# A change to a kernel

A Trainium2 kernel in Tile. Each change is traced through the code before it is run; then its result is given, and at the end why.

## The inputs

From the reference program:

~~~python
D_MODEL = 1024
BATCH = 1
SEQ = 128
DEPTH = 1
DEC_BATCH = 1
DEC_SEQ = 1024
PAST_LEN = 128
GRID_W = 64
POS_THETA = 10000.0
EPS = 1e-6
N_MOD = 6
A_GROUPS = 4
A_GROUP_DIM = 128
A_WIDTH = A_GROUPS * A_GROUP_DIM
CHUNK_MLP = 128
H_B = 4
DK = 128
DV = 128
QK_WIDTH = H_B * DK
V_WIDTH = H_B * DV
CHUNK_REC = 32
IN_SPLITS = (A_WIDTH, A_WIDTH, QK_WIDTH, QK_WIDTH, QK_WIDTH, V_WIDTH, V_WIDTH, D_MODEL, D_MODEL)
IN_WIDTH = A_WIDTH * 2 + QK_WIDTH * 3 + V_WIDTH * 2 + D_MODEL * 2
PEER_HEADS = 8
N_KEYS = 128
N_EXPERTS = N_KEYS * N_KEYS
PEER_TOPK = 16
PEER_QHALF = 128
PEER_QDIM = 2 * PEER_QHALF
PEER_BLOCK = 128
kernel_name = "hybrid_gmlp_hgrn2_peer_diffusion_step"
_first_inputs = setup_inputs
_narrow_inputs = setup_inputs
~~~

The reference program's inputs, by name, type and shape:

~~~text
x_prompt: float32 [1, 128, 1024]
x_sample: float32 [1, 1024, 1024]
state_hgrn: float32 [1, 1, 2, 4, 128, 128]
c: float32 [1, 1024]
c_ctx: float32 [1024]
w_ada: float32 [1, 1024, 6144]
b_ada: float32 [1, 6144]
norm1_g: float32 [1, 1024]
w_in: float32 [1, 1024, 5632]
sgu_norm_g: float32 [1, 512]
w_spatial: float32 [1, 4, 128, 128]
b_spatial: float32 [1, 4, 128]
hgrn_lb: float32 [2, 2, 512]
hgrn_norm_g: float32 [1, 4, 128]
w_proj_a: float32 [1, 512, 1024]
w_proj_b: float32 [1, 512, 1024]
w_out: float32 [1, 1024, 1024]
norm2_g: float32 [1, 1024]
peer_w_q: float32 [1, 1024, 2048]
peer_sub_keys: float32 [1, 8, 2, 128, 128]
peer_u: float32 [1, 16384, 1024]
peer_v: float32 [1, 16384, 1024]
final_norm_g: float32 [1024]
~~~

## The kernel

This version passes the check below. Parts that the changes do not touch are left out, as marked.

~~~python
from collections import deque
from contextlib import ExitStack
import numpy as np
import concourse.bass as bass
import concourse.tile as tile
from concourse import mybir
from concourse._compat import with_exitstack
F32 = mybir.dt.float32
F32R = mybir.dt.float32r
F16 = mybir.dt.float16
U8 = mybir.dt.uint8
U32 = mybir.dt.uint32
I32 = mybir.dt.int32
AF = mybir.ActivationFunctionType
OP = mybir.AluOpType
AX = mybir.AxisListType
D = 1024
NT = 9
NS = 8
EPS = 1e-6
CF = {}
NGR = 4
RATE = (2, 2, 1, 3, 7)
OFFS = [0, 16, 24, 29, 33, 36, 38, 40] + list(range(42, 50))
LENS = [16, 8, 5, 4, 3, 2, 2, 2] + [1] * 8
NC_ = 50
TB = 32
OT = 8
GI = 4
U_ZI, U_HG, U_GR = 0, 4, 16
GATHER = [0, 1, 2, 3]
DENSE = [5, 6, 7, 8, 4]
ND = len(DENSE)
TD = 128 * ND
RES = 3
ROT = ND - RES
@with_exitstack
def hybrid_kernel(ctx, tc, x_all, pos, c2t, w_ada, b_ada, wst, wspt, bsp, lbraw, vecs, fng, skt, state,
                  ut, urow, vrow, masks, ident_d, small, y_p, y_s, ns):
    nc = tc.nc
    V, A, P, G = nc.vector, nc.scalar, nc.tensor, nc.gpsimd
    consts = ctx.enter_context(tc.tile_pool(name="consts", bufs=1, side="left"))
    dram = ctx.enter_context(tc.tile_pool(name="dram", bufs=1, space=bass.MemoryType.DRAM))
    psum = ctx.enter_context(tc.tile_pool(name="psum", bufs=1, space=bass.MemoryType.PSUM))
    def pmm(name="pmm"):
        return psum.tile([128, 512], F32, name=name, tag="mm", bufs=6)
    def ptp(name="ptp"):
        return psum.tile([128, 512], F32, name=name, tag="tp", bufs=2)
    xs_d = dram.tile([NT, 128, D], F32, name="xs_d")
    x1_d = dram.tile([NT, 128, D], F32, name="x1_d")
    gate_d = dram.tile([4, D], F32, name="gate_d")
    G_d = dram.tile([TD // TB, 128, 128, TB], F32, name="G_d")
    hT_d = dram.tile([2, 128, 8, 512], F32, name="hT_d")
    h2T_d = dram.tile([2, 128, 8, TD], F32, name="h2T_d")
    mg_d = [dram.tile([2, 128, 8, 512], F32, name=f"mg_d{g}") for g in range(2)]
    o_d = dram.tile([NT, 128, 512], F32, name="o_d")
    h2r_d = dram.tile([NT, 128, D], F32, name="h2r_d")
    ident = consts.tile([128, 128], F32, name="ident")
    nc.sync.dma_start(ident, ident_d)
    nhalf = consts.tile([128, 16], F32, name="nhalf")
    V.memset(nhalf, -0.5)
    vec = consts.tile([128, 24], F32, name="vec")
    nc.sync.dma_start(vec, vecs)
    modT = consts.tile([128, 4, 8, 2], F32, name="modT")
    aT = consts.tile([128, 2, 8, 2], F32, name="aT")
    oss = consts.tile([128, NT, 4], F32, name="oss")
    hgh = consts.tile([128, 4], F32, name="hgh")
    V.tensor_scalar(hgh, vec[:, 20:24], 0.5, None, op0=OP.mult)
    lb = consts.tile([128, 3, 8], F32, name="lb")
    def rstd_of(pool, ss, n, k=1):
        r = pool.tile([128, k], F32, name="rstd", tag=f"rstd{k}", bufs=4)
        G.tensor_scalar(r, ss, 1.0 / n, EPS, op0=OP.mult, op1=OP.add)
        G.tensor_tensor(r, r, nhalf[:, 0:k], op=OP.pow)
        return r
    def split(src, H, L):
        A.activation(H, src, AF.Copy)
        V.tensor_tensor(out=L, in0=src, in1=H.bitcast(F32), op=OP.subtract)
    def mmx(ps, a, b, first, last):
        if len(a) == 1:
            P.matmul(ps, a[0], b[0], start=first, stop=last)
        else:
            P.matmul(ps, a[0], b[0], start=first, stop=False)
            P.matmul(ps, a[0], b[1], start=False, stop=False)
            P.matmul(ps, a[1], b[0], start=False, stop=last)
    def cut(parts, *ix):
        return [p[ix] for p in parts]
    def rap(t, off, dims):
        a = t[:]
        return bass.AP(tensor=a.tensor, offset=a.offset + off, ap=[list(a.ap[0])] + dims)
    ph1 = ExitStack()
    wp = ph1.enter_context(tc.tile_pool(name="wp", bufs=2, side="right"))
    def load_unit(src):
        raw = wp.tile([128, 1024], F32, name="wraw", bufs=3)
        nc.sync.dma_start(raw, src)
        return raw
    choose_q, gather_q = deque(), deque()
    def advance(q, n):
        while q and n > 0:
            try:
                next(q[0])
                n -= 1
            except StopIteration:
                q.popleft()
    rate = {"choose": 0, "gather": 0}
    def unit(u, native=False):
        advance(choose_q, rate["choose"])
        advance(gather_q, rate["gather"])
        raw = load_unit(wst[u])
        if native:
            return [raw]
        H = wp.tile([128, 1024], F32R, name="wH", bufs=2)
        L = wp.tile([128, 1024], F32R, name="wL", bufs=2)
        split(raw, H, L)
        return [H, L]
    p0 = ph1.enter_context(tc.tile_pool(name="p0", bufs=1, side="right"))
    c2 = p0.tile([128, 8, 2], F32, name="c2")
    nc.sync.dma_start(c2, c2t)
    cth = p0.tile([128, 8, 2], F32, name="cth")
    A.activation(cth, c2, AF.Tanh, scale=0.5)
    sc2 = p0.tile([128, 8, 2], F32, name="sc2")
    V.scalar_tensor_tensor(sc2, cth, 1.0, c2, op0=OP.add, op1=OP.mult)
    V.tensor_scalar(sc2, sc2, 0.5, None, op0=OP.mult)
    kinds = {0: ("T", 0), 1: ("T", 1), 2: ("G", 0), 3: ("T", 2), 4: ("T", 3), 5: ("G", 1)}
    def ada(m):
        for half in range(2):
# ... lines 126 to 133 left out
            bt = p0.tile([2, 512], F32, name="bt", bufs=1)
# ... lines 135 to 150 left out
    def norm_T(pool, xn, which, cnd, parts, back=None, to_dram=None):
        n = len(xn)
        T = n * 128
        for k in range(8):
# ... lines 155 to 159 left out
            else:
                full = pool.tile([128, 512], F32, name="full", tag="h512", bufs=CF['h512'])
            A.activation(full[:, 0:T], pt[:, 0:T], AF.Identity, scale=aT[:, which, k, cnd:cnd + 1],
                         bias=modT[:, 2 * which, k, cnd:cnd + 1])
            if to_dram is not None:
                z2 = [pool.tile([128, 512], F32R, name="z" + z, bufs=2) for z in "HL"]
# ... lines 166 to 172 left out
    def norm_rows(pool, x):
        ss = pool.tile([128, 1], F32, name="ss", bufs=4)
        sqj = pool.tile([128, D], F16, name="sqj", tag="sqj", bufs=1)
        A.activation(sqj, x, AF.Square, accum_out=ss)
        r = rstd_of(pool, ss, D)
        A.activation(x, x, AF.Copy, scale=r)
        return x
    def norm1(pool, tiles, parts, to_dram=None):
        xn = []
        for t in tiles:
            x = pool.tile([128, D], F32, name="x", tag="row4", bufs=CF['row4'])
            nc.sync.dma_start(x, x_all[t])
            if t > 0:
                pe = pool.tile([128, D], F32, name="pe", bufs=2)
                nc.sync.dma_start(pe, pos[t - 1])
                V.tensor_tensor(out=x, in0=x, in1=pe, op=OP.add)
                nc.sync.dma_start(xs_d[t], x)
            xn.append(norm_rows(pool, x))
        norm_T(pool, xn, 0, 0 if tiles[0] == 0 else 1, parts, to_dram=to_dram)
    def proj_rows(u0, opd, n, evac, native, half=None):
        ps = [pmm("prow") for _ in range(n)]
        for u in range(4):
            w = unit(u0 + u, native)
            o = [opd(2 * u), opd(2 * u + 1)]
            for i in range(n):
                for kk in range(2):
                    k = 2 * u + kk
                    mmx(ps[i], cut(o[kk], slice(None), slice(i * 128, (i + 1) * 128)),
                        cut(w, slice(None), slice(kk * 512, (kk + 1) * 512)), k == 0, k == 7)
        for i in range(n):
            evac(i, ps[i])
    def projT(ps, w, opd, nk=8, w0=0):
        for k in range(nk):
            mmx(ps, cut(w, slice(None), slice((w0 + k) * 128, (w0 + k + 1) * 128)), opd(k), k == 0, k == nk - 1)
    def hgrn(pool, blocks, proj, vsrc, states):
        NB = len(blocks)
        NTOK = NB * 128
        K2 = pool.tile([128, 2, NTOK], F32, name="K2")
        Q2 = pool.tile([128, 2, NTOK], F32, name="Q2")
        F2 = pool.tile([128, 2, NTOK], F32, name="F2")
        q = pool.tile([128, NTOK], F32, name="q")
        T2 = pool.tile([128, 2, NTOK // 2], F32, name="T2")
        for j in range(3):
            def ev(ps, s, h, j=j):
                if j == 0:
                    A.activation(q[:, s], ps, AF.Copy)
                else:
                    d = j - 1
                    ix = d * 4 + h
                    A.activation(F2[:, d, s], ps, AF.Tanh, scale=0.5)
                    V.tensor_scalar(F2[:, d, s], F2[:, d, s], lb[:, 1, ix:ix + 1], lb[:, 2, ix:ix + 1],
                                    op0=OP.mult, op1=OP.add)
                    V.tensor_scalar(K2[:, d, s], F2[:, d, s], -1.0, 1.0, op0=OP.mult, op1=OP.add)
                    V.tensor_tensor(out=Q2[:, 1 - d, s], in0=q[:, s], in1=F2[:, d, s], op=OP.mult)
            proj(j, ev)
        sets = [(b, min(4, NB - b)) for b in range(0, NB, 4)]
        ST = pool.tile([128, NB, 128], F32, name="ST", bufs=1)
# ... lines 230 to 239 left out
        for lev in range(7):
            w = 1 << lev
            Kc = pool.tile([128, NTOK], F32, name="Kc", bufs=1)
# ... lines 243 to 269 left out
        S = None
        if states is not None:
            h = blocks[0][1]
            S = [pool.tile([128, NB, 128], F32, name=f"S{d}") for d in range(2)]
            nc.sync.dma_start(S[0][:, 0, :], state[0, h])
            nc.sync.dma_start(S[1][:, NB - 1, :], state[1, h])
        for d in range(2):
# ... lines 277 to 280 left out
            for b0 in range(0, len(order), 4):
# ... lines 282 to 286 left out
                kn = pool.tile([128, 512], F32, name="kn", tag="kn", bufs=2)
# ... lines 288 to 292 left out
                if S is None:
                    sn = pool.tile([128, 512], F32, name="kn", tag="kn", bufs=2)
                    A.activation(sn[:, :n * 128], pu[:, :n * 128], AF.Copy)
                    for i, b in enumerate(ts4):
                        nc.sync.dma_start(ns[d, blocks[b][1]], sn[:, i * 128:(i + 1) * 128])
                else:
                    for i, b in enumerate(ts4):
                        V.scalar_tensor_tensor(S[d][:, b + 1 - 2 * d, :], S[d][:, b, :],
                                               F2[:, d, T128 + b:T128 + b + 1], pu[:, i * 128:(i + 1) * 128],
                                               op0=OP.mult, op1=OP.add)
        for b0, n in sets:
            po = ptp("po")
            for i in range(n):
                b = b0 + i
                o = po[:, i * 128:(i + 1) * 128]
                ts = slice(b * 128, (b + 1) * 128)
                P.matmul(o, ST[:, b, :], vsrc(*blocks[b]), start=True, stop=(S is None))
                if S is not None:
                    P.matmul(o, Q2[:, 1, ts], S[0][:, b, :], start=False, stop=False)
                    P.matmul(o, Q2[:, 0, ts], S[1][:, b, :], start=False, stop=True)
            osb = pool.tile([128, 512], F32, name="kn", tag="kn", bufs=2)
            A.activation(osb[:, :n * 128], po[:, :n * 128], AF.Copy)
            for i in range(n):
                t, h = blocks[b0 + i]
                sqj = pool.tile([128, 128], F16, name="osq", bufs=1)
                A.activation(sqj, osb[:, i * 128:(i + 1) * 128], AF.Square, accum_out=oss[:, t, h:h + 1])
                nc.sync.dma_start(o_d[t][:, h * 128:(h + 1) * 128], osb[:, i * 128:(i + 1) * 128])
    C = {}
    def top16(gp, s, v_, i_, n):
        V.max(v_[:, 0:8], s)
        V.max_index(i_[:, 0:8], v_[:, 0:8], s)
        m = gp.tile([128, 128], F32, name="mrep", bufs=2)
        V.match_replace(m[:, :n], v_[:, 0:8], s, -3.0e38)
        V.max(v_[:, 8:16], m[:, :n])
        V.max_index(i_[:, 8:16], v_[:, 8:16], m[:, :n])
    def combine(gp, t, tv, ti):
        cand = gp.tile([128, 8, NC_], F32, name="cand", bufs=1)
# ... lines 330 to 333 left out
        V.tensor_tensor(out=cand[:, :, 42:50], in0=tv[:, :, 0, 8:16],
                        in1=tv[:, :, 1, 0:1].to_broadcast([128, 8, 8]), op=OP.add)
        cv = gp.tile([128, 8, 16], F32, name="cv", bufs=1)
        cp = gp.tile([128, 8, 16], U32, name="cp", bufs=1)
        for h in range(8):
            if h % 2 == 0:
                yield
            top16(gp, cand[:, h, :], cv[:, h, :], cp[:, h, :], NC_)
        yield
        itf = gp.tile([128, 8, 2, 16], F16, name="itf", bufs=1)
        V.tensor_copy(itf, ti)
        pf = gp.tile([128, 8, 16], F16, name="pf", bufs=1)
        V.tensor_copy(pf, cp)
        res = gp.tile([128, 3, 128], F32, name="res", bufs=1)
        r3 = lambda x: x.rearrange("p (a b) -> p a b", a=8)
        cp8 = gp.tile([128, 2, 8, 16, 16], F16, name="cp8", tag="c8", bufs=1)
        cmp_, prod = cp8[:, 0], cp8[:, 1]
        SH = [128, 8, 16, 16]
        hk = lambda x: x[:, :, None, :].to_broadcast(SH)
        lp = lambda x: x[:, :, :, None].to_broadcast(SH)
        cst = lambda x: x[:, None].to_broadcast(SH)
        def tree(dst):
            for n in (8, 4, 2):
                V.tensor_tensor(out=prod[:, :, 0:n, :], in0=prod[:, :, 0:n, :], in1=prod[:, :, n:2 * n, :],
                                op=OP.add)
            V.tensor_tensor(out=dst, in0=prod[:, :, 0, :], in1=prod[:, :, 1, :], op=OP.add)
        V.tensor_tensor(out=cmp_, in0=hk(pf), in1=cst(C["coff"]), op=OP.is_ge)
        di = gp.tile([128, 8, 16], F16, name="di", bufs=1)
        V.tensor_tensor(out=di[:, :, 0:15], in0=itf[:, :, 0, 1:16], in1=itf[:, :, 0, 0:15], op=OP.subtract)
        V.memset(di[:, :, 15:16], 0.0)
        V.tensor_tensor(out=prod, in0=cmp_, in1=lp(di), op=OP.mult)
        yield
        tree(r3(res[:, 0]))
        V.tensor_tensor(out=r3(res[:, 0]), in0=r3(res[:, 0]),
                        in1=itf[:, :, 0, 0:1].to_broadcast([128, 8, 16]), op=OP.add)
        yield
        V.tensor_tensor(out=prod, in0=cmp_, in1=cst(C["clen"]), op=OP.mult)
        ro = gp.tile([128, 8, 16], F16, name="ro", bufs=1)
        tree(ro)
        V.tensor_tensor(out=pf, in0=pf, in1=ro, op=OP.subtract)
        yield
        V.tensor_tensor(out=cmp_, in0=hk(pf), in1=cst(C["cj"]), op=OP.is_equal)
        V.tensor_tensor(out=prod, in0=cmp_, in1=lp(itf[:, :, 1, :]), op=OP.mult)
        yield
        tree(r3(res[:, 1]))
        ex = gp.tile([128, 8, 16], F32, name="ex", bufs=1)
        V.tensor_tensor(out=ex, in0=cv, in1=cv[:, :, 0:1].to_broadcast([128, 8, 16]), op=OP.subtract)
        A.activation(ex, ex, AF.Exp)
        sm = gp.tile([128, 8], F32, name="sm", bufs=1)
        V.tensor_reduce(out=sm, in_=ex, axis=AX.X, op=OP.add)
        V.reciprocal(sm, sm)
        V.tensor_tensor(out=r3(res[:, 2]), in0=ex, in1=sm[:, :, None].to_broadcast([128, 8, 16]), op=OP.mult)
        yield
        if t in GATHER:
            ga = gat.tile([128, 128], F32, name=f"ga{t}")
            V.tensor_copy(ga, res[:, 2])
            ix = gat.tile([128, 128], I32, name=f"ix{t}")
            V.scalar_tensor_tensor(ix, res[:, 0], 128.0, res[:, 1], op0=OP.mult, op1=OP.add)
            gather_q.append(gather(t, ga, ix))
        else:
            pt = ptp("pidx")
            for a in range(3):
                P.transpose(pt[:, a * 128:(a + 1) * 128], res[:, a, :], ident)
            rt = gp.tile([128, 4, 128], F16, name="rt", bufs=4)
            V.tensor_copy(rt[:, 0:2].rearrange("p a b -> p (a b)"), pt[:, 0:256])
            gs = gp.tile([128, 128], F32, name="gs", bufs=1)
            V.tensor_scalar(gs, pt[:, 256:384], 16384.0, None, op0=OP.mult)
            V.tensor_copy(rt[:, 2], gs)
            V.tensor_tensor(out=rt[:, 3], in0=gs, in1=rt[:, 2], op=OP.subtract)
            choose_q.append(build_G(gp, DENSE.index(t), rt))
    def build_G(gp, i, rt):
        SH = [128, 128, OT]
        tk = lambda x: x[:, None, :].to_broadcast(SH)
        for b in range(128 // TB):
            Gs = [gp.tile([128, 64, TB], F32, name="Gs", tag="b8", bufs=4) for _ in range(2)]
            for q8 in range(TB // OT):
                oh = gp.tile([128, 4, 128, OT], F16, name="oh", tag="c8", bufs=1)
                t8 = slice(b * TB + q8 * OT, b * TB + (q8 + 1) * OT)
                yield
                V.tensor_tensor(out=oh[:, 0], in0=C["iota8"], in1=tk(rt[:, 1, t8]), op=OP.is_equal)
                V.tensor_tensor(out=oh[:, 1], in0=C["iota8"], in1=tk(rt[:, 0, t8]), op=OP.is_equal)
                V.tensor_tensor(out=oh[:, 2], in0=oh[:, 1], in1=tk(rt[:, 2, t8]), op=OP.mult)
                V.tensor_tensor(out=oh[:, 3], in0=oh[:, 1], in1=tk(rt[:, 3, t8]), op=OP.mult)
                for q4 in range(OT // 4):
                    pg = ptp("pG")
                    for tt in range(4):
                        for a in range(2):
                            P.matmul(pg[:, tt * 128:(tt + 1) * 128], oh[:, 0, :, q4 * 4 + tt],
                                     oh[:, 2 + a, :, q4 * 4 + tt], start=(a == 0), stop=(a == 1))
                    c = q8 * OT + q4 * 4
                    for z in range(2):
                        A.activation(Gs[z][:, :, c:c + 4].rearrange("p i t -> p t i"),
                                     pg.rearrange("p (t i) -> p t i", t=4)[:, :, z * 64:(z + 1) * 64],
                                     AF.Copy, scale=1.0 / 16384)
            for z in range(2):
                nc.sync.dma_start(G_d[i * (128 // TB) + b][:, z * 64:(z + 1) * 64, :], Gs[z])
    def group(gp, tiles, hpar, mgd, native):
        n = len(tiles)
        T = n * 128
        cnd = 0 if tiles[0] == 0 else 1
        opd_h = lambda k: cut(hpar, slice(None), k, slice(0, T))
        def h512(name):
            return gp.tile([128, 512], F32, name=name, tag="h512", bufs=CF['h512'])
        def newy(name):
            if native:
                return [gp.tile([128, 4, 128], F32, name=name, tag="y4", bufs=2)]
            return [gp.tile([128, 4, 512], F32R, name=name + z, tag="b8", bufs=4) for z in "HL"]
        def dest(parts, c):
            return parts[0][:, c, :] if native else h512("full")[:, 0:T]
        def finish(full, parts, c):
            if not native:
                split(full, parts[0][:, c, :], parts[1][:, c, :])
        orst = rstd_of(gp, oss[:, tiles[0]:tiles[0] + n].rearrange("p a b -> p (a b)"), 128, n * 4)
        yb = newy("yb")
        ybr = []
        def ev_zg(i, ps):
            t = tiles[i]
            th = h512("th")
            A.activation(th, ps, AF.Tanh, scale=0.5)
            V.scalar_tensor_tensor(th, th, 1.0, ps, op0=OP.add, op1=OP.mult)
            onf = gp.tile([128, 512], F32, name="on", bufs=2)
            nc.sync.dma_start(onf, o_d[t])
            on = onf.rearrange("p (a b) -> p a b", a=4)
            for c in range(4):
                V.scalar_tensor_tensor(th[:, c * 128:(c + 1) * 128], on[:, c], orst[:, i * 4 + c:i * 4 + c + 1],
                                       th[:, c * 128:(c + 1) * 128], op0=OP.mult, op1=OP.mult)
            ybr.append(th.rearrange("p (a b) -> p a b", a=4))
        u = U_GR
        proj_rows(u, opd_h, n, ev_zg, native)
        for c in range(4):
            pt = ptp("pyb")
            for i in range(n):
                P.transpose(pt[:, i * 128:(i + 1) * 128], ybr[i][:, c, :], ident)
            full = dest(yb, c)
            A.activation(full, pt[:, :T], AF.Copy, scale=hgh[:, c:c + 1])
            finish(full, yb, c)
        vr = []
        def ev_zv(i, ps):
            gv = h512("gv")
            A.activation(gv, ps, AF.Gelu_apprx_tanh)
            ss = gp.tile([128, 1], F32, name="ss", bufs=4)
            sqj = gp.tile([128, D], F16, name="sqj", tag="sqj", bufs=1)
            A.activation(sqj[:, 0:512], gv, AF.Square, accum_out=ss)
            r = rstd_of(gp, ss, 512)
            A.activation(gv, gv, AF.Copy, scale=r)
            vr.append(gv)
        proj_rows(u + 4, opd_h, n, ev_zv, native)
        ya = newy("ya")
# ... lines 482 to 498 left out
        if native:
            mg = [gp.tile([128, 8, 128], F32, name="mgp")]
        for j in range(8):
# ... lines 502 to 510 left out
            for b, y in enumerate((ya, yb)):
                ps = pmm("ppab")
                projT(ps[:, :T], w, lambda k: cut(y, slice(None), k, slice(0, T)), nk=4, w0=4 * b)
                V.scalar_tensor_tensor(gs[b][:, :T], gs[b][:, :T], 1.0, ps[:, :T], op0=OP.add, op1=OP.mult)
            if native:
                V.tensor_tensor(out=mg[0][:, j, :], in0=gs[0][:, :T], in1=gs[1][:, :T], op=OP.add)
            else:
                V.tensor_tensor(out=gs[0], in0=gs[0], in1=gs[1], op=OP.add)
                for z in range(2):
                    mz = gp.tile([128, 512], F32R, name="mz", tag="h512", bufs=CF['h512'])
                    if z == 0:
                        mH = mz
                        A.activation(mz, gs[0], AF.Copy)
                    else:
                        V.tensor_tensor(out=mz, in0=gs[0], in1=mH.bitcast(F32), op=OP.subtract)
                    nc.sync.dma_start(mgd[z][:, j, :], mz.bitcast(F32))
        xr = []
        for i in range(n):
            x = gp.tile([128, D], F32, name="xr", tag="row4", bufs=CF['row4'])
            nc.sync.dma_start(x, (x_all if tiles[i] == 0 else xs_d)[tiles[i]])
            xr.append(x)
        for half in range(2):
            s = slice(half * 512, half * 512 + 512)
            gt1 = gp.tile([128, 512], F32, name="gate1", bufs=1)
            nc.sync.dma_start(gt1, gate_d[cnd:cnd + 1, s].to_broadcast([128, 512]))
            V.tensor_scalar(gt1, gt1, 0.5, None, op0=OP.mult)
            cur = {}
            def opd_m(k):
                if native:
                    return [mg[0][:, k, :]]
                if k % 2 == 0:
                    mt = gp.tile([128, 2, 2, 512], F32R, name="mt", tag="b8", bufs=4)
                    G.dma_start(mt, mgd[:, :, k:k + 2, :].rearrange("z p k t -> p z k t"))
                    cur["m"] = mt
                return [cur["m"][:, 0, k % 2, :], cur["m"][:, 1, k % 2, :]]
            def ev_o(i, ps, s=s, gt1=gt1):
                tmp = h512("otmp")
                V.tensor_tensor(out=tmp, in0=ps, in1=gt1, op=OP.mult)
                V.tensor_tensor(out=xr[i][:, s], in0=xr[i][:, s], in1=tmp, op=OP.add)
            proj_rows(u + 36 + 4 * half, opd_m, n, ev_o, native)
        xn = []
        for i in range(n):
            nc.sync.dma_start(x1_d[tiles[i]], xr[i])
            xn.append(norm_rows(gp, xr[i]))
        if native:
            h2 = [gp.tile([128, 8, 128], F32, name="h2p")]
        else:
            h2 = [[gp.tile([128, 4, 512], F32R, name="h2" + z, tag="b8", bufs=4) for _ in range(2)] for z in "HL"]
            class Two:
                def __init__(self, a):
                    self.a = a
                def __getitem__(self, ix):
                    p, k, t = ix
                    return self.a[k // 4][p, k % 4, t]
            h2 = [Two(a) for a in h2]
        gl = [i for i in range(n) if tiles[i] in GATHER]
        def back(k, full):
            m = len(gl)
            pb = ptp("pback")
            for a, i in enumerate(gl):
                P.transpose(pb[:, a * 128:(a + 1) * 128], full[:, i * 128:(i + 1) * 128], ident)
            hb = h512("hb")
            A.activation(hb[:, :m * 128], pb[:, :m * 128], AF.Copy)
            for a, i in enumerate(gl):
                nc.sync.dma_start(h2r_d[tiles[i]][:, k * 128:(k + 1) * 128], hb[:, a * 128:(a + 1) * 128])
        norm_T(gp, xn, 1, cnd, h2, back if gl else None)
        for i in range(n):
            if tiles[i] in DENSE:
                c0 = DENSE.index(tiles[i]) * 128
                for z in range(2):
                    for kh in range(2):
                        nc.sync.dma_start(h2T_d[z][:, kh * 4:kh * 4 + 4, c0:c0 + 128],
                                          h2[z].a[kh][:, :, i * 128:(i + 1) * 128].bitcast(F32))
        tv = [gp.tile([128, 8, 2, 16], F32, name="tv", bufs=n) for _ in range(n)]
        ti = [gp.tile([128, 8, 2, 16], U32, name="ti", bufs=n) for _ in range(n)]
        opd_q = lambda k: cut(h2, slice(None), k, slice(0, T))
        for b in range(16):
            w = unit(u + 44 + b, native)
            skb = gp.tile([128, 128], F32, name="skb", bufs=2)
# ... lines 590 to 592 left out
            qs = h512("qs")
            A.activation(qs[:, :T], ps[:, :T], AF.Copy)
            pss = ptp("psc")
            for i in range(n):
                P.matmul(pss[:, i * 128:(i + 1) * 128], qs[:, i * 128:(i + 1) * 128], skb, start=True, stop=True)
            for i in range(n):
                top16(gp, pss[:, i * 128:(i + 1) * 128], tv[i][:, b // 2, b % 2, :], ti[i][:, b // 2, b % 2, :], 128)
        for i in sorted(range(n), key=lambda i: tiles[i] in GATHER):
            choose_q.append(combine(gp, tiles[i], tv[i], ti[i]))
    def gather(t, ga, ix):
        cnd = 0 if t == 0 else 1
        row = lambda name: gat.tile([128, D], F32, name=name, tag="grow", bufs=NGR)
        h2r = gat.tile([128, D], F32, name="h2r", bufs=1)
        nc.sync.dma_start(h2r, h2r_d[t])
        acc = gat.tile([128, D], F32, name="acc", bufs=1)
        for h in range(8):
            dots = gat.tile([128, 16], F32, name="dots", bufs=2)
            for k in range(16):
                ur = row("gu")
                c = h * 16 + k
                G.indirect_dma_start(out=ur, out_offset=None, in_=urow,
                                     in_offset=bass.IndirectOffsetOnAxis(ap=ix[:, c:c + 1], axis=0))
                jk = gat.tile([128, D], F16, name="jk", bufs=1)
                V.scalar_tensor_tensor(jk, ur, 1.0, h2r, op0=OP.mult, op1=OP.mult, accum_out=dots[:, k:k + 1])
                yield
            act = gat.tile([128, 16], F32, name="act", bufs=2)
            A.activation(act, dots, AF.Gelu_apprx_tanh)
            V.tensor_tensor(out=act, in0=act, in1=ga[:, h * 16:(h + 1) * 16], op=OP.mult)
            for k in range(16):
                vr = row("gv")
                c = h * 16 + k
                G.indirect_dma_start(out=vr, out_offset=None, in_=vrow,
                                     in_offset=bass.IndirectOffsetOnAxis(ap=ix[:, c:c + 1], axis=0))
                if c == 0:
                    V.tensor_scalar(acc, vr, act[:, 0:1], None, op0=OP.mult)
                else:
                    V.scalar_tensor_tensor(acc, vr, act[:, k:k + 1], acc, op0=OP.mult, op1=OP.add)
                yield
        gt2 = row("gt2")
        nc.sync.dma_start(gt2, gate_d[2 + cnd:3 + cnd, :].to_broadcast([128, D]))
        fg = row("fg")
        nc.sync.dma_start(fg, fng[None].to_broadcast([128, D]))
        final(gat, t, acc, [acc], row("x1"), gt2, fg)
    def final(pool, t, dst, src, x1, gt2, fg):
# ... lines 637 to 641 left out
        V.tensor_tensor(out=dst, in0=dst, in1=x1, op=OP.add)
        ss = pool.tile([128, 1], F32, name="ss", bufs=2)
        jk = pool.tile([128, D], F16, name="jk", bufs=1)
        A.activation(jk, dst, AF.Square, accum_out=ss)
        r = rstd_of(pool, ss, D)
        V.scalar_tensor_tensor(dst, dst, r, fg, op0=OP.mult, op1=OP.mult)
# ... lines 648 to 651 left out
    bigl = ctx.enter_context(tc.tile_pool(name="bigl", bufs=1, side="left"))
    def bigpair(name, T):
        r = [bigl.tile([128, 8, TD], F32R, name=name + z, tag="big" + z, bufs=1) for z in "HL"]
        return [x[:, :, 0:T] for x in r]
    lbr = p0.tile([128, 2, 8], F32, name="lbr")
    nc.sync.dma_start(lbr, lbraw)
    lbm = p0.tile([128, 8], F32, name="lbm")
    V.tensor_tensor(out=lbm, in0=lbr[:, 0], in1=lbr[:, 1], op=OP.max)
    lbe = p0.tile([128, 2, 8], F32, name="lbe")
    V.tensor_tensor(out=lbe, in0=lbr, in1=lbm[:, None, :].to_broadcast([128, 2, 8]), op=OP.subtract)
    A.activation(lbe, lbe, AF.Exp)
    V.tensor_tensor(out=lbm, in0=lbe[:, 0], in1=lbe[:, 1], op=OP.add)
    V.reciprocal(lbm, lbm)
    V.tensor_tensor(out=lb[:, 0], in0=lbe[:, 0], in1=lbm, op=OP.mult)
    V.tensor_scalar(lb[:, 1], lb[:, 0], -0.5, 0.5, op0=OP.mult, op1=OP.add)
    V.tensor_scalar(lb[:, 2], lb[:, 0], 0.5, 0.5, op0=OP.mult, op1=OP.add)
    def consts_of(gp, masks_too, iota):
        r = {}
        if masks_too:
            r["mk"] = gp.tile([128, 8, 128], U8, name="mk")
            for z in range(2):
                mk32 = gp.tile([128, 4, 128], I32, name="mk32", tag="kn", bufs=2)
                nc.sync.dma_start(mk32, masks[:, 4 * z:4 * z + 4, :])
                V.tensor_copy(r["mk"][:, 4 * z:4 * z + 4, :], mk32)
        if iota is not None:
            r["wsp"] = gp.tile([128, 4, 128], F32, name="wsp")
            nc.sync.dma_start(r["wsp"], wspt)
            r["bsb"] = gp.tile([128, 4, 128], F32, name="bsb")
            nc.sync.dma_start(r["bsb"], bsp[None].to_broadcast([128, 4, 128]))
            cs3 = gp.tile([128, 3, 16, 16], F16, name="cs3")
            sm33 = gp.tile([128, 1024], F32, name="sm33", tag="row4", bufs=CF['row4'])
            nc.sync.dma_start(sm33[:, 0:768], small[:, 1024:1792])
            V.tensor_copy(cs3.rearrange("p a b c -> p (a b c)"), sm33[:, 0:768])
            r["coff"], r["clen"], r["cj"] = cs3[:, 0], cs3[:, 1], cs3[:, 2]
        if iota:
            r["iota8"] = gp.tile([128, 128, OT], F16, name="iota8")
            sm32 = gp.tile([128, 1024], F32, name="sm32", tag="row4", bufs=CF['row4'])
            nc.sync.dma_start(sm32, small[:, 0:1024])
            V.tensor_copy(r["iota8"].rearrange("p a b -> p (a b)"), sm32)
        return r
    GA, GB = [5, 6, 7, 8], [1, 2, 3, 4]
    phh = ExitStack()
    h2p = phh.enter_context(tc.tile_pool(name="hTB", bufs=1, side="right"))
    pc = ExitStack()
    pcp = pc.enter_context(tc.tile_pool(name="pcp", bufs=1, side="right"))
    hTp = [pcp.tile([128, 8, 128], F32, name="hTp")]
    hTA = bigpair("hTA", 512)
    CF.update(h512=2, row4=5)
    with tc.tile_pool(name="p1", bufs=1, side="left") as p1:
        norm1(p1, [0], hTp)
        norm1(p1, GA, hTA)
        norm1(p1, GB, None, hT_d)
    gat = ctx.enter_context(tc.tile_pool(name="gat", bufs=1, side="left"))
    hTB = [h2p.tile([128, 8, 512], F32R, name="hTB" + z) for z in "HL"]
    for z in range(2):
        G.dma_start(hTB[z], hT_d[z])
    vp = pcp.tile([128, 512], F32, name="vp")
    with tc.tile_pool(name="php", bufs=1, side="right") as hp:
        C.update(consts_of(hp, True, None))
        def ev_vp(i, ps):
            A.activation(vp, ps, AF.Copy)
        proj_rows(U_ZI, lambda k: [hTp[0][:, k, :]], 1, ev_vp, True)
        def proj_p(j, ev):
            for h in range(4):
                w = unit(U_HG + h * 3 + j, True)
                ps = pmm("php")
                projT(ps[:, 0:128], w, lambda k: [hTp[0][:, k, :]])
                ev(ps[:, 0:128], slice(h * 128, (h + 1) * 128), h)
        hgrn(hp, [(0, h) for h in range(4)], proj_p, lambda t, h: vp[:, h * 128:(h + 1) * 128], None)
    CF.update(h512=5, row4=2)
    with tc.tile_pool(name="pgp", bufs=1, side="right") as hp:
# ... lines 723 to 729 left out
    rate.update(gather=RATE[0])
    hp = phh.enter_context(tc.tile_pool(name="hp", bufs=1, side="right"))
    C.update(consts_of(hp, True, None))
    vall = hp.tile([128, NS, 512], F32, name="vall")
    for g in range(2):
        def ev_v(i, ps, g=g):
            A.activation(vall[:, (1 - g) * 4 + i, :], ps, AF.Copy)
        proj_rows(U_ZI, lambda k, g=g: cut(hTs[g], slice(None), k), 4, ev_v, False)
    for h in range(4):
        def proj_s(j, ev, h=h):
            w = unit(U_HG + h * 3 + j)
            for g in range(2):
                ps = pmm("ph")
                projT(ps, w, lambda k, g=g: cut(hTs[g], slice(None), k))
                ev(ps, slice((1 - g) * 512, (2 - g) * 512), h)
        hgrn(hp, [(t, h) for t in range(1, 9)], proj_s, lambda t, h: vall[:, t - 1, h * 128:(h + 1) * 128], True)
    phh.close()
    CF.update(h512=6, row4=4)
    gp = phg.enter_context(tc.tile_pool(name="gp", bufs=1, side="right"))
    C.update(consts_of(gp, False, True))
    rate.update(gather=RATE[1])
    group(gp, GA, hTA, mg_d[0], False)
    hTBr = bigpair("hTBr", 512)
    for z in range(2):
        G.dma_start(hTBr[z], hT_d[z])
    rate.update(gather=RATE[2], choose=RATE[3])
    group(gp, GB, hTBr, mg_d[1], False)
    rate.update(choose=0, gather=0)
    h2D = bigpair("h2D", TD)
    for z in range(2):
        G.dma_start(h2D[z], h2T_d[z])
    advance(choose_q, 1000)
    phg.close()
    ph1.close()
    dp = ctx.enter_context(tc.tile_pool(name="dp", bufs=1, side="right"))
    HS = TD // 2
    po = [[pmm("pout") for _ in range(2)] for _ in range(RES)]
    accd = [dp.tile([128, D], F32, name=f"accd{i}") for i in range(ROT)]
    vt = vrow.rearrange("(e p) d -> e p d", p=128)
    def out_res(e, aH, aL, vH, vL):
        for i in range(RES):
            t = slice(i * 128, (i + 1) * 128)
            for n in range(2):
                s = slice(n * 512, n * 512 + 512)
                mmx(po[i][n], [aH[:, t], aL[:, t]], [vH[:, s], vL[:, s]], e == 0, e == 127)
    def out_rot(e, grp):
        for i in range(ROT):
            t = slice((RES + i) * 128, (RES + i + 1) * 128)
            for n in range(2):
                s = slice(n * 512, n * 512 + 512)
                pr = ptp("prot")
                for m, (aH, aL, vH, vL) in enumerate(grp):
                    mmx(pr, [aH[:, t], aL[:, t]], [vH[:, s], vL[:, s]], m == 0, m == len(grp) - 1)
                if e < GI:
                    V.tensor_copy(accd[i][:, s], pr)
                else:
                    V.tensor_tensor(out=accd[i][:, s], in0=accd[i][:, s], in1=pr, op=OP.add)
    pend = None
    grp = []
    for e in range(128):
        advance(gather_q, RATE[4])
        if e % GI == 0:
            Gt = dp.tile([128, TD // TB, GI, TB], F32, name="Gt", bufs=2)
            nc.sync.dma_start(Gt.rearrange("p b i t -> p b (i t)"),
                              G_d.rearrange("b p i t -> p b (i t)")[:, :, e * TB:(e + GI) * TB])
        ur = dp.tile([128, 1024], F32, name="ur", tag="raw", bufs=3)
        nc.sync.dma_start(ur, ut[e])
        vr = dp.tile([128, 1024], F32, name="vr", tag="raw", bufs=3)
        nc.sync.dma_start(vr, vt[e])
        uH = dp.tile([128, 1024], F32R, name="uH", bufs=2)
        uL = dp.tile([128, 1024], F32R, name="uL", bufs=2)
        split(ur, uH, uL)
        vH = dp.tile([128, 1024], F32R, name="vH", bufs=GI)
        vL = dp.tile([128, 1024], F32R, name="vL", bufs=GI)
        split(vr, vH, vL)
        a = dp.tile([128, TD], F32, name="a", bufs=2)
        for hs in range(2):
            ph = ptp("pH")
            projT(ph[:, :HS], [uH, uL], lambda k: cut(h2D, slice(None), k, slice(hs * HS, (hs + 1) * HS)))
            A.activation(a[:, hs * HS:(hs + 1) * HS], ph[:, :HS], AF.Gelu_apprx_tanh)
        a3 = a.rearrange("p (b t) -> p b t", t=TB)
        V.tensor_tensor(out=a3, in0=a3, in1=Gt[:, :, e % GI, :], op=OP.mult)
        aH = dp.tile([128, TD], F32R, name="aH", bufs=GI + 1)
        aL = dp.tile([128, TD], F32R, name="aL", bufs=GI + 1)
        split(a, aH, aL)
        if pend is not None:
            out_res(*pend)
        pend = (e, aH, aL, vH, vL)
        grp.append((aH, aL, vH, vL))
        if len(grp) == GI:
            out_res(*pend)
            pend = None
            out_rot(e, grp)
            grp = []
    gt2 = dp.tile([128, D], F32, name="gt2d")
    nc.sync.dma_start(gt2, gate_d[3:4, :].to_broadcast([128, D]))
    fgd = dp.tile([128, D], F32, name="fgd")
    nc.sync.dma_start(fgd, fng[None].to_broadcast([128, D]))
    for i in range(ND):
        dst = accd[i - RES] if i >= RES else dp.tile([128, D], F32, name="ftmp", bufs=1)
        x1 = dp.tile([128, D], F32, name="x1", tag="raw", bufs=3)
        final(dp, DENSE[i], dst, po[i] if i < RES else [dst], x1, gt2, fgd)
    advance(gather_q, 10000)
def _pos_table(n):
    r = np.repeat(np.arange(n // 64, dtype=np.float32), 64)
    col = np.tile(np.arange(64, dtype=np.float32), n // 64)
    omega = (1.0 / (10000.0 ** (np.arange(256, dtype=np.float64) / 256))).astype(np.float32)
    ar, ac = r[:, None] * omega, col[:, None] * omega
    return np.concatenate([np.sin(ar), np.cos(ar), np.sin(ac), np.cos(ac)], axis=-1).astype(np.float32)
def _masks():
    s = np.arange(128)[:, None]
    t = np.arange(128)[None, :]
    m = np.zeros((128, 8, 128), np.int32)
    for lev in range(7):
        w = 1 << lev
        m[:, lev] = (s // (2 * w) == t // (2 * w)) & (s // w != t // w)
    return m
def _layout(ins):
    f = lambda n: np.ascontiguousarray(np.asarray(ins[n], dtype=np.float32))
    def tu(w, c0):
        k = w.shape[0] // 128
        return w[:, c0:c0 + 128].reshape(k, 128, 128).transpose(1, 0, 2)
    def nu(w, c0):
        b = w[:, c0:c0 + 512].reshape(-1, 2, 128, 512).transpose(0, 2, 1, 3)
        return [x for x in b]
# ... lines 855 to 870 left out
    for b in range(16):
        units.append(tu(wq, b * 128))
    a = {}
    a["x_all"] = np.concatenate([f("x_prompt")[0], f("x_sample")[0]], axis=0).reshape(NT, 128, D)
    a["pos"] = _pos_table(1024).reshape(8, 128, D)
    a["c2t"] = np.stack([f("c_ctx"), f("c")[0]]).reshape(2, 8, 128).transpose(2, 1, 0)
    wa = f("w_ada")[0]
    a["w_ada"] = np.stack([x.reshape(128, 1024) for nb in range(12) for x in nu(wa, nb * 512)])
    a["b_ada"] = f("b_ada")[0]
    a["wst"] = np.stack([x.reshape(128, 1024) for x in units])
    a["wspt"] = f("w_spatial")[0].transpose(2, 0, 1)
    a["bsp"] = f("b_spatial")[0]
    a["lbraw"] = f("hgrn_lb").reshape(2, 8, 128).transpose(2, 0, 1)
    a["vecs"] = np.concatenate([f("norm1_g")[0].reshape(8, 128), f("norm2_g")[0].reshape(8, 128),
                                f("sgu_norm_g")[0].reshape(4, 128), f("hgrn_norm_g")[0].reshape(4, 128)]).T
    a["fng"] = f("final_norm_g")
# ... lines 887 to 891 left out
    a["masks"] = _masks()
    a["ident_d"] = np.eye(128, dtype=np.float32)
    sm = np.zeros((128, 1792), np.float32)
    sm[:, 0:1024] = np.repeat(np.arange(128), OT)
    sm[:, 1024:1280] = np.repeat(OFFS[1:] + [1000], 16)
    sm[:, 1280:1536] = np.repeat(LENS[:15] + [0], 16)
    sm[:, 1536:1792] = np.repeat(np.arange(16), 16)
    a["small"] = sm
    return {k: np.ascontiguousarray(v) for k, v in a.items()}
_OUTS = [((128, D), "float32"), ((8, 128, D), "float32"), ((2, 4, 128, 128), "float32")]
def kernel(**inputs):
# ... lines 903 to 907 left out
    for name, a in _layout(inputs).items():
        arrays[f"in_{name}_dram"] = a
        args.append(nc.dram_tensor(f"in_{name}_dram", a.shape, mybir.dt.from_np(a.dtype),
                                   kind="ExternalInput").ap())
    for i, (shape, dtype) in enumerate(_OUTS):
        dt = mybir.dt.from_np(np.dtype(dtype))
        args.append(nc.dram_tensor(f"out_{i}_dram", shape, dt, kind="ExternalOutput").ap())
    with _tile.TileContext(nc) as tc:
# ... lines 916 to 920 left out
~~~

## The check

Each version is built for the chip and then run in the instruction-level simulator with its race detector on. The run must end, and the outputs must be finite and agree with the reference within bounds. A version can fail by a data race, a semaphore race, a deadlock, NaN or inf, wrong values, a read of memory that it has not written, or a refusal by the build. The simulator fills memory that was never written with NaN and refuses most reads of bytes that still belong to an earlier tile. Tile gives a tile its slot at its first write; tiles of one tag take their slots in the order in which the code first writes them, while other ready work may be reordered; a deadlock over slots is found when the kernel is built. The race detector takes semaphore waits and drains, with what follows from them, as order. Queue order serves between TensorE's matmuls and transposes, except in the row-tile case below; on another engine it does not order a compute instruction's write after an earlier compute instruction's read, whatever the distance. It also counts as data races, when nothing orders them, two engines on one PSUM bank and 32-partition quadrant, reads included; two matmuls from different row tiles of one tiling mode into one bank and quadrant; and two Pool instructions in which different Q7 cores both read or both write the same 16 partitions, the cores being counted from each operand's start partition. A wait on an engine's compute instruction covers its earlier compute instructions. Most reads of SBUF or PSUM bytes last written under another tensor's name are refused, padding included.

## Change 1, to the kernel above

~~~diff
--- before.py
+++ after.py
@@ -20,16 +20,16 @@
 EPS = 1e-6
 CF = {}
 NGR = 4
-RATE = (2, 2, 1, 3, 7)
+RATE = (2, 2, 2, 3, 6, 4)
 OFFS = [0, 16, 24, 29, 33, 36, 38, 40] + list(range(42, 50))
 LENS = [16, 8, 5, 4, 3, 2, 2, 2] + [1] * 8
 NC_ = 50
 TB = 32
-OT = 8
+OT = 4
 GI = 4
 U_ZI, U_HG, U_GR = 0, 4, 16
-GATHER = [0, 1, 2, 3]
-DENSE = [5, 6, 7, 8, 4]
+GATHER = [0, 5, 1, 2]
+DENSE = [6, 7, 8, 3, 4]
 ND = len(DENSE)
 TD = 128 * ND
 RES = 3
@@ -93,7 +93,7 @@
         raw = wp.tile([128, 1024], F32, name="wraw", bufs=3)
         nc.sync.dma_start(raw, src)
         return raw
-    choose_q, gather_q = deque(), deque()
+    choose_q, build_q, gather_q = deque(), deque(), deque()
     def advance(q, n):
         while q and n > 0:
             try:
@@ -101,10 +101,12 @@
                 n -= 1
             except StopIteration:
                 q.popleft()
-    rate = {"choose": 0, "gather": 0}
+    rate = {"choose": 0, "build": 0, "gather": 0}
+    def tick():
+        advance(choose_q if choose_q else build_q, rate["choose" if choose_q else "build"])
+        advance(gather_q, rate["gather"])
     def unit(u, native=False):
-        advance(choose_q, rate["choose"])
-        advance(gather_q, rate["gather"])
+        tick()
         raw = load_unit(wst[u])
         if native:
             return [raw]
@@ -318,6 +320,7 @@
                 A.activation(sqj, osb[:, i * 128:(i + 1) * 128], AF.Square, accum_out=oss[:, t, h:h + 1])
                 nc.sync.dma_start(o_d[t][:, h * 128:(h + 1) * 128], osb[:, i * 128:(i + 1) * 128])
     C = {}
+    GA, GB = [5, 6, 7, 8], [1, 2, 3, 4]
     def top16(gp, s, v_, i_, n):
         V.max(v_[:, 0:8], s)
         V.max_index(i_[:, 0:8], v_[:, 0:8], s)
@@ -346,8 +349,8 @@
         V.tensor_copy(pf, cp)
         res = gp.tile([128, 3, 128], F32, name="res", bufs=1)
         r3 = lambda x: x.rearrange("p (a b) -> p a b", a=8)
-        cp8 = gp.tile([128, 2, 8, 16, 16], F16, name="cp8", tag="c8", bufs=1)
-        cmp_, prod = cp8[:, 0], cp8[:, 1]
+        cmp_ = gp.tile([128, 8, 16, 16], F16, name="cmp", tag="c4", bufs=3)
+        prod = gp.tile([128, 8, 16, 16], F16, name="prod", tag="c4", bufs=3)
         SH = [128, 8, 16, 16]
         hk = lambda x: x[:, :, None, :].to_broadcast(SH)
         lp = lambda x: x[:, :, :, None].to_broadcast(SH)
@@ -400,33 +403,41 @@
             V.tensor_scalar(gs, pt[:, 256:384], 16384.0, None, op0=OP.mult)
             V.tensor_copy(rt[:, 2], gs)
             V.tensor_tensor(out=rt[:, 3], in0=gs, in1=rt[:, 2], op=OP.subtract)
-            choose_q.append(build_G(gp, DENSE.index(t), rt))
+            build_q.append(build_G(gp, DENSE.index(t), rt))
     def build_G(gp, i, rt):
         SH = [128, 128, OT]
         tk = lambda x: x[:, None, :].to_broadcast(SH)
-        for b in range(128 // TB):
-            Gs = [gp.tile([128, 64, TB], F32, name="Gs", tag="b8", bufs=4) for _ in range(2)]
-            for q8 in range(TB // OT):
-                oh = gp.tile([128, 4, 128, OT], F16, name="oh", tag="c8", bufs=1)
-                t8 = slice(b * TB + q8 * OT, b * TB + (q8 + 1) * OT)
-                yield
-                V.tensor_tensor(out=oh[:, 0], in0=C["iota8"], in1=tk(rt[:, 1, t8]), op=OP.is_equal)
-                V.tensor_tensor(out=oh[:, 1], in0=C["iota8"], in1=tk(rt[:, 0, t8]), op=OP.is_equal)
-                V.tensor_tensor(out=oh[:, 2], in0=oh[:, 1], in1=tk(rt[:, 2, t8]), op=OP.mult)
-                V.tensor_tensor(out=oh[:, 3], in0=oh[:, 1], in1=tk(rt[:, 3, t8]), op=OP.mult)
-                for q4 in range(OT // 4):
-                    pg = ptp("pG")
-                    for tt in range(4):
-                        for a in range(2):
-                            P.matmul(pg[:, tt * 128:(tt + 1) * 128], oh[:, 0, :, q4 * 4 + tt],
-                                     oh[:, 2 + a, :, q4 * 4 + tt], start=(a == 0), stop=(a == 1))
-                    c = q8 * OT + q4 * 4
+        def one_hots(t0):
+            oh = gp.tile([128, 4, 128, OT], F16, name="oh", tag="c4", bufs=3)
+            ts = slice(t0, t0 + OT)
+            V.tensor_tensor(out=oh[:, 0], in0=C["iota"], in1=tk(rt[:, 1, ts]), op=OP.is_equal)
+            V.tensor_tensor(out=oh[:, 1], in0=C["iota"], in1=tk(rt[:, 0, ts]), op=OP.is_equal)
+            V.tensor_tensor(out=oh[:, 2], in0=oh[:, 1], in1=tk(rt[:, 2, ts]), op=OP.mult)
+            V.tensor_tensor(out=oh[:, 3], in0=oh[:, 1], in1=tk(rt[:, 3, ts]), op=OP.mult)
+            return oh
+        ahead = deque()
+        for t0 in range(0, 128 + 2 * OT, OT):
+            if t0 < 128:
+                ahead.append(one_hots(t0))
+            if t0 >= 2 * OT:
+                oh = ahead.popleft()
+                tc0 = (t0 - 2 * OT) % TB
+                if tc0 == 0:
+                    Gs = [gp.tile([128, 64, TB], F32, name="Gs", tag="b8", bufs=4) for _ in range(2)]
+                pg = ptp("pG")
+                for tt in range(OT):
+                    for a in range(2):
+                        P.matmul(pg[:, tt * 128:(tt + 1) * 128], oh[:, 0, :, tt], oh[:, 2 + a, :, tt],
+                                 start=(a == 0), stop=(a == 1))
+                for z in range(2):
+                    A.activation(Gs[z][:, :, tc0:tc0 + OT].rearrange("p i t -> p t i"),
+                                 pg.rearrange("p (t i) -> p t i", t=OT)[:, :, z * 64:(z + 1) * 64],
+                                 AF.Copy, scale=1.0 / 16384)
+                if tc0 == TB - OT:
                     for z in range(2):
-                        A.activation(Gs[z][:, :, c:c + 4].rearrange("p i t -> p t i"),
-                                     pg.rearrange("p (t i) -> p t i", t=4)[:, :, z * 64:(z + 1) * 64],
-                                     AF.Copy, scale=1.0 / 16384)
-            for z in range(2):
-                nc.sync.dma_start(G_d[i * (128 // TB) + b][:, z * 64:(z + 1) * 64, :], Gs[z])
+                        nc.sync.dma_start(G_d[i * (128 // TB) + (t0 - 2 * OT) // TB][:, z * 64:(z + 1) * 64, :],
+                                          Gs[z])
+            yield
     def group(gp, tiles, hpar, mgd, native):
         n = len(tiles)
         T = n * 128
@@ -443,7 +454,7 @@
         def finish(full, parts, c):
             if not native:
                 split(full, parts[0][:, c, :], parts[1][:, c, :])
-        orst = rstd_of(gp, oss[:, tiles[0]:tiles[0] + n].rearrange("p a b -> p (a b)"), 128, n * 4)
+        orst = rstd_of(gp, oss[:, min(tiles):min(tiles) + n].rearrange("p a b -> p (a b)"), 128, n * 4)
         yb = newy("yb")
         ybr = []
         def ev_zg(i, ps):
@@ -455,7 +466,7 @@
             nc.sync.dma_start(onf, o_d[t])
             on = onf.rearrange("p (a b) -> p a b", a=4)
             for c in range(4):
-                V.scalar_tensor_tensor(th[:, c * 128:(c + 1) * 128], on[:, c], orst[:, i * 4 + c:i * 4 + c + 1],
+                V.scalar_tensor_tensor(th[:, c * 128:(c + 1) * 128], on[:, c], orst[:, (t - min(tiles)) * 4 + c:(t - min(tiles)) * 4 + c + 1],
                                        th[:, c * 128:(c + 1) * 128], op0=OP.mult, op1=OP.mult)
             ybr.append(th.rearrange("p (a b) -> p a b", a=4))
         u = U_GR
@@ -531,7 +542,7 @@
             xr.append(x)
         for half in range(2):
             s = slice(half * 512, half * 512 + 512)
-            gt1 = gp.tile([128, 512], F32, name="gate1", bufs=1)
+            gt1 = gp.tile([128, 512], F32, name="gate1", tag="on", bufs=2)
             nc.sync.dma_start(gt1, gate_d[cnd:cnd + 1, s].to_broadcast([128, 512]))
             V.tensor_scalar(gt1, gt1, 0.5, None, op0=OP.mult)
             cur = {}
@@ -555,6 +566,8 @@
         if native:
             h2 = [gp.tile([128, 8, 128], F32, name="h2p")]
         else:
+            advance(choose_q, 10000)
+            advance(build_q, 10000)
             h2 = [[gp.tile([128, 4, 512], F32R, name="h2" + z, tag="b8", bufs=4) for _ in range(2)] for z in "HL"]
             class Two:
                 def __init__(self, a):
@@ -597,7 +610,7 @@
                 P.matmul(pss[:, i * 128:(i + 1) * 128], qs[:, i * 128:(i + 1) * 128], skb, start=True, stop=True)
             for i in range(n):
                 top16(gp, pss[:, i * 128:(i + 1) * 128], tv[i][:, b // 2, b % 2, :], ti[i][:, b // 2, b % 2, :], 128)
-        for i in sorted(range(n), key=lambda i: tiles[i] in GATHER):
+        for i in sorted(range(n), key=lambda i: (tiles[i] in GATHER) != (tiles is GA)):
             choose_q.append(combine(gp, tiles[i], tv[i], ti[i]))
     def gather(t, ga, ix):
         cnd = 0 if t == 0 else 1
@@ -684,12 +697,11 @@
             V.tensor_copy(cs3.rearrange("p a b c -> p (a b c)"), sm33[:, 0:768])
             r["coff"], r["clen"], r["cj"] = cs3[:, 0], cs3[:, 1], cs3[:, 2]
         if iota:
-            r["iota8"] = gp.tile([128, 128, OT], F16, name="iota8")
+            r["iota"] = gp.tile([128, 128, OT], F16, name="iota")
             sm32 = gp.tile([128, 1024], F32, name="sm32", tag="row4", bufs=CF['row4'])
-            nc.sync.dma_start(sm32, small[:, 0:1024])
-            V.tensor_copy(r["iota8"].rearrange("p a b -> p (a b)"), sm32)
+            nc.sync.dma_start(sm32[:, 0:128 * OT], small[:, 0:128 * OT])
+            V.tensor_copy(r["iota"].rearrange("p a b -> p (a b)"), sm32[:, 0:128 * OT])
         return r
-    GA, GB = [5, 6, 7, 8], [1, 2, 3, 4]
     phh = ExitStack()
     h2p = phh.enter_context(tc.tile_pool(name="hTB", bufs=1, side="right"))
     pc = ExitStack()
@@ -752,12 +764,16 @@
     hTBr = bigpair("hTBr", 512)
     for z in range(2):
         G.dma_start(hTBr[z], hT_d[z])
-    rate.update(gather=RATE[2], choose=RATE[3])
+    rate.update(gather=RATE[2], choose=RATE[3], build=RATE[5])
     group(gp, GB, hTBr, mg_d[1], False)
-    rate.update(choose=0, gather=0)
+    rate.update(choose=0, gather=0, build=0)
     h2D = bigpair("h2D", TD)
     for z in range(2):
         G.dma_start(h2D[z], h2T_d[z])
+    nd = sum(t in DENSE for t in GB)
+    while len(choose_q) > len(GB) - nd:
+        advance(choose_q, 1)
+    advance(build_q, 1000)
     advance(choose_q, 1000)
     phg.close()
     ph1.close()
@@ -802,7 +818,7 @@
         vH = dp.tile([128, 1024], F32R, name="vH", bufs=GI)
         vL = dp.tile([128, 1024], F32R, name="vL", bufs=GI)
         split(vr, vH, vL)
-        a = dp.tile([128, TD], F32, name="a", bufs=2)
+        a = dp.tile([128, TD], F32, name="a", bufs=3)
         for hs in range(2):
             ph = ptp("pH")
             projT(ph[:, :HS], [uH, uL], lambda k: cut(h2D, slice(None), k, slice(hs * HS, (hs + 1) * HS)))
@@ -892,7 +908,7 @@
     a["masks"] = _masks()
     a["ident_d"] = np.eye(128, dtype=np.float32)
     sm = np.zeros((128, 1792), np.float32)
-    sm[:, 0:1024] = np.repeat(np.arange(128), OT)
+    sm[:, 0:128 * OT] = np.repeat(np.arange(128), OT)
     sm[:, 1024:1280] = np.repeat(OFFS[1:] + [1000], 16)
     sm[:, 1280:1536] = np.repeat(LENS[:15] + [0], 16)
     sm[:, 1536:1792] = np.repeat(np.arange(16), 16)
~~~

### Trace

1. Hunks in order.
- Constants: `RATE` gains a sixth entry, `OT` becomes 4, `GATHER=[0,5,1,2]`, `DENSE=[6,7,8,3,4]`.
- Queues: `build_q` and `tick()` appear, and `GA, GB` are defined earlier.
- `combine`: `cmp_` and `prod` become two tiles of tag `c4`, bufs 3.
- `build_G`: `oh` uses `c4` with two one-hots ahead, and `Gs` (tag `b8`) is created when `tc0 == 0`.
- `group`: `orst` indexing, `gate1` under tag `on`, two drains before `h2`, a new sort key.
- `iota8` becomes `iota`, the tail drains in three parts, `a` gets 3 buffers, and `small` has 512 iota columns.

2. Tile sets. The two lists cover 0..8 once, with ND=5 and TD=640 unchanged. `h2T_d` columns come from `DENSE.index`: GA fills 0..383 (6,7,8) and GB fills 384..639 (3,4). `G_d` uses the same index, and `final(dp, DENSE[i], ...)` follows the list. Tile 0 is not dense, so `gate_d[3:4]` stays right.

3. Does gather(5) read written rows? In GA, `gl=[0]`, so `back` transposes one block and stores `h2r_d[5]`. `x1_d[5]` is stored before `norm_rows`. Both precede combine(5), which first runs in GB. `ga5` and `ix5` are written before `gather_q.append`. The output lines of `final` are left out; it was already called with tiles 0 to 8.

4. `orst`: `min(tiles)` equals `tiles[0]` for [0], GA and GB, and `t - min(tiles)` equals `i`. The values are the same.

5. Iota. `np.repeat(np.arange(128), 4)` has 512 entries for `sm[:, 0:512]`. The load takes 512 columns into `sm32[:, 0:512]`, and the copy reads exactly those. `iota` is [128,128,4], matching `SH`. Columns 1024 onwards are untouched, and the unwritten part of `sm32` is never read.

6. `build_G` by hand. `t0` runs 0,4,...,132, which is 34 yields.
- t0=0 and 4: one-hots only.
- t0=8: third one-hot, then the first is popped, `tc0=0`, `Gs` made.
- t0=36: `tc0=28`, DMA to `G_d[4i+0]`.
- t0=40: `tc0=0`, a new pair.
- t0=132: pops the one-hot for 124, `tc0=28`, DMA to `4i+3`, and `ahead` is empty.

Each pair receives eight 4-column writes, all 32 columns. `pg` uses 4×128=512 fp32, one bank. Each column group finishes its start/stop pair before the next start, so clearing the bank's bits does no harm.

7. `c4` slots. Three `oh` live at most; the fourth is first written after the matmuls that read the first in code order. In `combine` only two of three are live, with `cmp_` written before `prod`. Can a combine sit half done with its `c4` pair during a build? In GB, `choose_q` empties before `build_q` runs. In the tail, `while len(choose_q) > len(GB) - nd` runs with 4-2=2. The `advance(choose_q, 1)` that pops combine(4) goes on to the first segment of combine(1), which writes `cand` and stops at the h=0 yield, before any `c4` write. No clash.

8. `b8` slots, the place for a deadlock. Units in GB: 4 (zg), 4 (zv), 4 more, 24 in the j loop (inferred from `u + 36`, as the lines are left out), 8 (o), 16 (queries). Combines make 40 visible yields at 3 per unit, so they end in unit 14. Builds start in unit 15, inside the j loop, where `yb` and `ya` hold all four slots. The first `Gs` write therefore waits. Does the j loop need anything a blocked build holds? The build holds two `tp` banks and `c4`; the printed j-loop lines use `pmm` and `h512`. The earlier version also started its builds near unit 14 against the same four slots, with both `tp` banks exposed to the same wait. After j=7 the pairs move.

9. Output projection: one `Gs` pair (2) plus one `mt` (1) lives in code order. `mt`'s readers come before the next `mt`, and a pair's DMA comes before the next pair. Peak 3 of 4. Three builds are 102 yields at 4 per unit, ending in unit 40 of 44. `advance(build_q, 10000)` precedes `h2`, which takes all four slots, and no build remains across it. GB's own builds start after the queries, so `h2` is freed. `rt` holds three then two of 4.

10. `on` tag: `onf` has `name="on"` and `bufs=2`. `gate1` comes after every `onf` reader, and its two halves fit two slots. The second half is loaded by a new tile, so no overwrite under a reader.

11. Order of the sort: `tiles is GA` holds for the same list object. GA gives 5,6,7,8; GB gives 3,4,1,2, matching the tail's nd=2. Gather(0) has 256 yields: 40 in the recurrence, 120 in GA, 96 in GB by unit 48. Its `final` then runs in GB on `gat` tiles, with `x1_d[0]` and `gate_d` long written.

12. Space in the GB phase, bytes per partition.
- consts 1344, bigl 40960, wp 28672, p0 printed 2400.
- gat: 16384+4096+4096+128+2048+128+4096+192 = 31168.
- gp: h512 12288, row4 16384, b8 32768, sqj 2048, on 4096, wsp and bsb 4096, cs3 1536, iota 1024, tv and ti 8192, skb and mrep 2048, cand 1600, cv/cp/itf 1536, pf 256, res 1536, c4 12288, di/ro/ex/sm 1056, rt 4096, gs 512, ss and rstd 512 = 107872.

The total is 212416 against about 212,800 (224−16 KiB in the Trainium skill's SBUF page), slack about 400. Growth over the passing code is +4096−1024−2048=+1024. Tiles in left-out lines of `ada` could exceed the slack; no printed line shows that.

13. Space in the last phase. dp: Gt 20480, raw 12288, u 16384, v 32768, a 7680, aH/aL 25600, accd 8192, gt2d/fgd 8192, ftmp 4096, jk 2048, small 192 = 137920. With 1344+40960+31168 it is 211392, which fits. The native group's pool grows 2048 and lands near 208.7 KB, under the limit.

14. Weighing. No race, stale read or value change was found. The riskiest new access is the `Gs` pair living over eight ticks beside `ya`, `yb`, `mt` and `h2`; `advance(build_q, 10000)` before `h2` closes it. The remaining risks are the thin SBUF slack (H) and then slot deadlock (D). The forecast is a pass.

Verdict before the run: it passes the check (chance of passing: 81 in 100).

### Result

The version passed the check.

## Why change 1 passed

A near version deadlocked:

~~~text
DeadlockException: Deadlock detected!
Tile skb_12215 (needed by I-12216, InstDMACopy from kernel.py::601) is waiting for a slot of tag 'skb' (without tag= or offset=, a tile's tag is its name) of pool 'gp' (bufs=2); all of that tag's slots are held by skb_11969, skb_12091.
Tile Gs_11924 (needed by I-11935, InstActivation from kernel.py::433) is waiting for a slot of tag 'b8' of pool 'gp' (bufs=4); all of that tag's slots are held by h2H_11766, h2H_11767, h2L_11768, h2L_11769.
Tile oh_12043 (needed by I-12044, InstTensorTensor from kernel.py::413) is waiting for a slot of tag 'c4' of pool 'gp' (bufs=3); all of that tag's slots are held by oh_11919, oh_11937, oh_12027.
[cut]
~~~

From that version to this one:

~~~diff
--- before.py
+++ after.py
@@ -21,5 +21,5 @@
 CF = {}
 NGR = 4
-RATE = (2, 2, 2, 2, 6, 3)
+RATE = (2, 2, 2, 3, 6, 4)
 OFFS = [0, 16, 24, 29, 33, 36, 38, 40] + list(range(42, 50))
 LENS = [16, 8, 5, 4, 3, 2, 2, 2] + [1] * 8
@@ -567,4 +567,6 @@
             h2 = [gp.tile([128, 8, 128], F32, name="h2p")]
         else:
+            advance(choose_q, 10000)
+            advance(build_q, 10000)
             h2 = [[gp.tile([128, 4, 512], F32R, name="h2" + z, tag="b8", bufs=4) for _ in range(2)] for z in "HL"]
             class Two:
~~~

The weak point is `Gs` (tag `b8`, `bufs=4`) still being built when `h2` takes all four slots.

With `RATE` build 3 and choose 2, the 40 combine yields fill 20 units and builds start in unit 22. By unit 44, 69 of the 102 build yields are done, so the third build has only made its first one-hot. `h2` is then written, and at `t0=8` that build needs a `Gs`. The message agrees: Gs_11924 waits on `b8`, held by two h2H and two h2L. Three `oh` tiles fill `c4` and a fourth waits, as if `t0=8`, 12 and 16 were held. Likely two `pG` tiles hold both `tp` banks, so `pss = ptp("psc")` and the later query blocks, which must read `h2` before it is freed, cannot proceed. The skb wait fits, though the cut message names no `tp` tile.

The deciding rule, slots given at first write and in code order within a tag, comes from the stated Tile behaviour; the three waits come from the message, and the `tp` link that closes the cycle is inferred from the code.

In this version choose 3 and build 4 start builds in unit 15 and end them in unit 40, before `h2`. The two `advance(..., 10000)` calls then find no GA build left. Each edit alone should suffice (not run). The 44-unit count partly rests on left-out lines.

On a chip. No chip run of this version is shown, and a pass in the simulator leaves that open.

The trace in hindsight. The forecast was right. Step 9 decided it: 102 yields at 4 per unit, "ending in unit 40 of 44".

Step 14 is false in "`advance(build_q, 10000)` before `h2` closes it". By step 9's own count `build_q` is already empty after unit 40, so the rates 3 and 4 close it and the drain is a guard. The `Gs` pair never lives beside `h2` either. "Living over eight ticks" is false too: a pair spans eight yields, which at 4 per tick is two or three ticks.

The byte sums in steps 12 and 13 recount to 212416 and 211392. Step 8 rested on left-out j-loop lines, step 12 on `ada`, and "near 208.7 KB" in step 13 on unprinted native-phase tiles. The pass settles the space doubt and the early wait of `Gs` behind `ya` and `yb`.

To carry over. When generators paced by a rate share a slot tag with a later tile that takes every slot, count their yields up to that tile's first write, and check whether a blocked generator also holds PSUM slots that the tile's readers need.
